# A change to a kernel

A Trainium2 kernel in raw Bass. Each change is traced through the code before it is run; then its result is given, and at the end why.

## The inputs

From the reference program:

~~~python
D_MODEL = 1024
BATCH = 1
SEQ = 512
DEPTH = 2
DEC_BATCH = 8
DEC_SEQ = 1
PAST_LEN = 2048
PAGE_SIZE = 128
N_META = 16
N_HEADS = 8
HEAD_DIM = 64
N_KV_HEADS = 4
GROUP = N_HEADS // N_KV_HEADS
ROT_DIM = HEAD_DIM // 4
ROPE_THETA = 500000.0
ATT_W = N_HEADS * HEAD_DIM
KV_W = N_KV_HEADS * HEAD_DIM
N_IDX_HEADS = 8
IDX_DIM = 64
IDX_ROT_DIM = IDX_DIM // 4
IDX_W_SCALE = (N_IDX_HEADS * IDX_DIM) ** -0.5
TOPK_MAX = 256
QBLOCK = 128
N_REC_HEADS = 4
REC_KEY_DIM = 128
REC_VAL_DIM = 128
REC_W = N_REC_HEADS * REC_KEY_DIM
REC_V = N_REC_HEADS * REC_VAL_DIM
REC_CHUNK = 64
D_FF = -(-8 * D_MODEL // (3 * 256)) * 256
EPS = 1e-6
SPLIT_SIZES = (ATT_W, KV_W, KV_W, N_IDX_HEADS * IDX_DIM, IDX_DIM, N_IDX_HEADS,
               REC_W, REC_W, REC_V, REC_V, D_MODEL, D_MODEL)
D_IN = sum(SPLIT_SIZES)
kernel_name = "meta_dsa_hgrn2_gated_hybrid_step"
_drawn_inputs = setup_inputs
def setup_inputs(seed: int = 0) -> dict:
    key = jax.random.key(seed)
    ks = jax.random.split(key, 24)
    f32 = jnp.float32
    n_pages = PAST_LEN // PAGE_SIZE
    n_pool = (DEC_BATCH * n_pages * 5) // 4
    def nrm(k, shape, scale):
        return jax.random.normal(k, shape, f32) * scale
    def gain(k, shape):
        return 1.0 + 0.01 * jax.random.normal(k, shape, f32)
    page_table = jax.random.permutation(ks[7], n_pool)[:DEC_BATCH * n_pages].reshape(DEC_BATCH, n_pages).astype(jnp.int32)
    return {
        "x_prompt": nrm(ks[0], (BATCH, SEQ, D_MODEL), 1.0),
        "x_sample": nrm(ks[1], (DEC_BATCH, DEC_SEQ, D_MODEL), 1.0),
        "cache_k": nrm(ks[2], (DEPTH, n_pool, PAGE_SIZE, N_KV_HEADS, HEAD_DIM), 1.0),
        "cache_v": nrm(ks[3], (DEPTH, n_pool, PAGE_SIZE, N_KV_HEADS, HEAD_DIM), 1.0),
        "cache_idx_k": nrm(ks[4], (DEPTH, n_pool, PAGE_SIZE, IDX_DIM), 1.0),
        "state_rec": nrm(ks[5], (DEPTH, DEC_BATCH, N_REC_HEADS, REC_KEY_DIM, REC_VAL_DIM), 0.5),
        "page_table": page_table,
        "meta_tokens": nrm(ks[6], (N_META, D_MODEL), 1.0),
        "w_in": nrm(ks[8], (DEPTH, D_MODEL, D_IN), D_MODEL ** -0.5),
        "norm_mix": gain(ks[9], (DEPTH, D_MODEL)),
        "q_norm": gain(ks[10], (DEPTH, HEAD_DIM)),
        "k_norm": gain(ks[11], (DEPTH, HEAD_DIM)),
        "lb_raw": nrm(ks[12], (DEPTH, REC_W), 0.1),
        "rec_norm": gain(ks[13], (DEPTH, REC_VAL_DIM)),
        "w_pa": nrm(ks[14], (DEPTH, ATT_W, D_MODEL), ATT_W ** -0.5),
        "w_pb": nrm(ks[15], (DEPTH, REC_V, D_MODEL), REC_V ** -0.5),
        "w_o": nrm(ks[16], (DEPTH, D_MODEL, D_MODEL), D_MODEL ** -0.5),
        "norm_ffn": gain(ks[17], (DEPTH, D_MODEL)),
        "w_gu": nrm(ks[18], (DEPTH, D_MODEL, 2 * D_FF), D_MODEL ** -0.5),
        "w_down": nrm(ks[19], (DEPTH, D_FF, D_MODEL), D_FF ** -0.5),
    }
def setup_inputs(seed=0):
    import zlib
    import numpy as np
    out = dict(_drawn_inputs(seed))
    spreads = {}
    factors = {'norm_mix': 4.014, 'q_norm': 8.0, 'k_norm': 5.218, 'rec_norm': 8.0, 'norm_ffn': 4.936}
    for name, (base, spread) in spreads.items():
        noise = np.random.default_rng([zlib.crc32(name.encode()), seed]).standard_normal(out[name].shape)
        drawn = base * np.exp(spread * noise) if base else spread * noise
        out[name] = __import__('jax').numpy.asarray(drawn.astype(out[name].dtype))
    for name, factor in factors.items():
        out[name] = (out[name] * factor).astype(out[name].dtype)
    return out
~~~

## The kernel

This version passes the check below. Parts that the changes do not touch are left out, as marked.

~~~python
def constants():
    import numpy as np
    P, T, TP = 128, 536, 528
    parts, where, at = [], {}, 0
    def add(name, a):
        nonlocal at
        full = np.zeros((P, a.shape[1]), np.float32)
        full[: a.shape[0]] = a
        where[name] = (at, a.shape[0], a.shape[1])
        parts.append(full)
        at += a.shape[1]
    i = np.arange(P)
# ... lines 13 to 49 left out
        half = 64 >> lev
# ... lines 51 to 54 left out
def build(nc, t, out):
# ... lines 56 to 61 left out
    P = 128
    DEPTH, DM, DFF = 2, 1024, 2816
    NP, NB = 512, 8
    META = 16
    TP = NP + META
    T = TP + NB
# ... lines 68 to 74 left out
    TILES = [(128 * j, min(128, TP - 128 * j)) for j in range(5)]
    TILES_ALL = TILES[:4] + [(512, 24)]
    WIDTH = [128, 256, 384, 512, 528]
    SC_AT = [0, 0, 256, 640, 1152]
# ... lines 79 to 104 left out
    BEHIND = {7: ["new_flag", ("slots", 0), ("slots", 1)], 8: [("slots", 2), ("slots", 3)], 13: [("sel_turn", 0)],
              14: [("sel_dots", 0), ("sel_turn", 1)], 15: [("sel_dots", 1), ("sel_turn", 2)],
              16: [("sel_dots", 2), ("sel_turn", 3)], 17: [("sel_dots", 3)], 18: ["sel_rows"],
              19: [("v_turn", 0), ("v_turn", 1)], 20: ["sel_probs"], 21: ["sel_pv"], 22: ["sel_swap", ("v_turn", 2)]}
    for n in sorted(BEHIND):
        items += BEHIND[n]
    BLOCKS = 20
# ... lines 112 to 118 stand in the diff
    TAILS = [7, 3, 4, 5, 6]
    BLK = [(n2, 4) for n2 in range(4)] + [(n2, j) for n2 in range(4) for j in range(4)]
    PE_AHEAD = {1: [("diagonal", 0)], 2: [("diagonal", 1)], 4: [("level", 0, 0)], 6: [("level", 1, 0)],
                7: [("level", 2, 0)], 9: [("level", 3, 0), ("level_tail", 3)], 10: [("level", 4, 0), ("level_tail", 4)],
# ... lines 123 to 154 stand in the diff
        items.append("none")
    ITEM = {name: n for n, name in enumerate(items)}
    ITEMS = len(items)
    csts, where = t["constants"], t["where"]
    ctx = ExitStack()
    with ctx:
        def sb(name, shape, dt=f32):
            return ctx.enter_context(nc.sbuf_tensor(name, shape, dt))
        def sem(name):
            return ctx.enter_context(nc.semaphore(name))
# ... lines 165 to 174 left out
        state = sb("state", [P, 4, P])
# ... lines 176 to 224 left out
        TB = T * 4
        A = place("proj_att", [P, 13, T], 0)
        PB0 = 29248
        B = place("proj_rec", [P, 16, T], PB0)
# ... lines 229 to 268 left out
        s0 = place_n("s0", [P, 2, NB, P], 0)
# ... lines 270 to 274 left out
        decayed = place("decayed", [P, 2, 512], 6 * TB + 5 * 2048)
        Asc = place("Asc", [P, 4, 512], o_v)
        v_blk = place("v_blk", [NB, NB, P], o_v + 8192)
        k_s = place("k_s", [NB, 512], o_v + 12288)
# ... lines 279 to 289 left out
        acc = [ctx.enter_context(nc.psum_tensor(f"acc{i}", [P, 2, 512], f32)) for i in range(2)]
        work = [ctx.enter_context(nc.psum_tensor(f"work{i}", [P, 1024], f32)) for i in range(2)]
# ... lines 292 to 312 left out
        rec_filled = [sem(f"rec_filled{i}") for i in range(2)]
        rec_drained = [sem(f"rec_drained{i}") for i in range(2)]
        S = {n: sem(n) for n in (
            "vector_order scalar_order gpsimd_order loads_ready x_landed x_ready par_ready squares squares_used "
# ... lines 317 to 323 stand in the diff
            "x_updated act_done hid_hi hid_lo held y_ready y_stored0 y_stored1 "
            "gate_spilled0 gate_spilled1 gate_back0 gate_back1").split()}
        NORMS = 2
        def wait(eng, name, L, per, n):
            eng.wait_ge(S[name], L * per + n)
        def hold(eng):
            eng.sem_inc(S["held"], 1)
        def slot_of(item):
            return ITEM[item] % 2
        def wait_filled(eng, L, item):
            eng.wait_ge(filled[ITEM[item] % 2], L * (ITEMS // 2) + ITEM[item] // 2 + 1)
            return work[ITEM[item] % 2][:, :]
        def wait_drained(eng, L, item):
            eng.wait_ge(drained[ITEM[item] % 2], L * (ITEMS // 2) + ITEM[item] // 2 + 2)
        def rec_full(n):
            return rec[n][0] in ("diagonal", "level")
        def rec_tile(name):
            n = REC[name]
            return work[1][:, :] if rec_full(n) else work[1][:, 512 * (n % 2):512 * (n % 2) + 512]
        def wait_rec_filled(eng, L, name):
            eng.wait_ge(rec_filled[REC[name] % 2], L * REC_ODD[REC[name] % 2] + REC[name] // 2 + 1)
            return rec_tile(name)
        def wait_rec_drained(eng, L, name):
            eng.wait_ge(rec_drained[REC[name] % 2], L * REC_ODD[REC[name] % 2] + REC[name] // 2 + 1)
        def turn_tile_of(s):
            return work[0][:, 512 * s:512 * s + 512]
# ... lines 350 to 357 stand in the diff
            def __call__(self, ins):
                ins.then_inc(self.s, 1)
                self.n += 1
            def settle(self):
# ... lines 362 to 369 left out
        def store_state(sync, L, h):
            wait(sync, "s0_ready", L, 32, 8 * h + 8)
            sync.dma_start(out[9][ds(L, 1), :, h, :, :].rearrange("l b k v -> k (l b) v"), s0[:, h % 2, :, :])\
# ... lines 373 to 375 left out
        block = ctx.enter_context(nc.Block())
        @block.sync
        def _(sync):
# ... lines 379 to 409 left out
            for L in range(DEPTH):
# ... lines 411 to 456 left out
                for h in range(4):
                    if h < 2:
                        wait_rec_filled(sync, L, ("level", 6, 1))
                        wait(sync, "tail_filled", L, 5, 5)
                        hold(sync)
# ... lines 462 to 468 stand in the diff
                        .then_inc(S[f"s0_landed{h % 2}"], 16)
                    if h == 1:
                        wait(sync, "q_decayed", L, 2, 2)
# ... lines 472 to 476 left out
                wait(sync, "state_ready", L, 20, 20)
                sync.dma_start(out[5][ds(L, 1), 0, :, :, :].rearrange("l h k v -> k (l h) v"), state[:, :, :])\
                    .then_inc(S["state_stored"], 16)
                hold(sync)
                sync.wait_ge(S["s0_stored"], L * 64 + 64)
                wait_rec_filled(sync, L, ("state", 4))
                wait_rec_filled(sync, L, ("rec_out", 4))
                hold(sync)
                gate_return(1)
                for n in range(4, 2 * KT):
                    load_merge(n)
                with sync.Fori(0, 2) as g:
                    for i in range(4):
                        load(UO + g * 4 + i, UO // 4 + g, i, cols(t["w_o"], g * 512 + i * P), KT)
# ... lines 491 to 503 left out
            for j, (r0, n) in enumerate(TILES_ALL):
# ... lines 505 to 518 left out
        def _(pool):
            pool.wait_ge(S["par_ready"], 1)
            for L in range(DEPTH):
# ... lines 522 to 572 left out
                pool.drain().then_inc(lo_done, 3)
# ... lines 574 to 584 left out
                for n in range(24):
                    rest(UB + 8 + n, n % 4, KT)
                    if 11 <= n < 19:
                        if n == 11:
                            wait(pool, "rows_ready", L, 2, 1)
# ... lines 590 to 611 left out
        def _(pe):
# ... lines 613 to 625 left out
            for L in range(DEPTH):
# ... lines 627 to 770 left out
                for j in range(1, 5):
                    r0, n = TILES[j]
# ... lines 773 to 814 left out
                def sel_dots(r):
                    ps = begin(("sel_dots", r))
                    wait_drained(pe, L, ("sel_turn", r))
                    wait(pe, "q_sel_ready", L, 4, 4)
# ... lines 819 to 841 left out
                def sel_pv():
                    ps = begin("sel_pv")
                    wait_drained(pe, L, "sel_probs")
                    pe.wait_ge(S["v_gathered"], L * 256 + 256)
# ... lines 846 to 856 left out
                def v_turn(c):
                    r0, n = TILES[c]
# ... lines 859 to 878 left out
                def qk(block):
                    n2, j = BLK[block]
                    r0, n = TILES[j]
                    for s in range(2):
                        pe.wait_ge(qk_drained[s], L * BLOCKS + block + 1)
                    hold(pe)
                    for c in range(0, WIDTH[j], 512):
                        w = min(512, WIDTH[j] - c)
                        for s in range(2):
                            p0 = 64 * s
                            key = A[p0:p0 + 64, 4 + n2 // 2, :] if 64 * (n2 % 2) == p0 else k_dup[p0:p0 + 64, n2 // 2, :]
                            mm = pe.matmul(acc[s][0:n, c // 512, 0:w], A[p0:p0 + 64, n2, r0:r0 + n], key[:, c:c + w],
# ... lines 891 to 893 left out
                def turn(block, s):
                    n2, j = BLK[block]
                    n, ps = TILES[j][1], turn_tile_of(s)
                    if L * BLOCKS + block:
                        pe.wait_ge(turn_drained[s], L * BLOCKS + block)
                        wait(pe, "pv_drained", L, BLOCKS, block)
                    wait(pe, "probs", L, 40, 2 * block + s + 1)
# ... lines 901 to 905 left out
                def pv(block):
                    n2, j = BLK[block]
                    n, ps = TILES[j][1], pv_tile()
                    for s in range(2):
                        pe.wait_ge(turn_drained[s], L * BLOCKS + block + 1)
                    hold(pe)
                    for c in range(j + 1):
                        w = min(P, WIDTH[j] - c * P)
# ... lines 914 to 919 stand in the diff
                    if n >= 2:
                        wait_rec_drained(pe, L, rec[n - 2])
                    if n >= 1 and (rec_full(n) or rec_full(n - 1)):
                        wait_rec_drained(pe, L, rec[n - 1])
                    return rec_tile(name)
                def rec_finish(mm, name):
                    mm.then_inc(rec_filled[REC[name] % 2], 1)
                def sample_turn(name):
                    ps = rec_begin(name)
                    if name == "k_sample":
                        wait(pe, "keys", L, 4, 4)
                    src = B[:, 8:12, TP:T] if name == "v_sample" else K[:, :, TP:T]
                    for h in range(4):
                        mm = transpose(ps[0:NB, h * P:(h + 1) * P], src[:, h, :])
                    rec_finish(mm, name)
                def late_v_turn(c):
                    r0, n = TILES[c]
                    ps = rec_begin(("v_turn", c))
                    for h in range(4):
                        mm = transpose(ps[0:n, h * P:(h + 1) * P], B[:, 8 + h, r0:r0 + n])
                    rec_finish(mm, ("v_turn", c))
                def diagonal(hp):
                    ps = rec_begin(("diagonal", hp))
                    wait(pe, "keys", L, 4, 4)
                    for m in range(8):
                        h, c = 2 * hp + m // 4, m % 4
                        mm = pe.matmul(ps[:, m * P:(m + 1) * P], K[:, h, c * P:(c + 1) * P], B[:, h, c * P:(c + 1) * P],
                                       start=True, stop=True)
                    rec_finish(mm, ("diagonal", hp))
                def level(lev, hp):
                    ps, at = rec_begin(("level", lev, hp)), X[lev % 3]
# ... lines 951 to 955 left out
                    rec_finish(mm, ("level", lev, hp))
                def level_tail(lev):
                    m = TAILS.index(lev)
                    if m:
                        wait(pe, "tail_drained", L, 5, m)
                    left, right = (K, B) if lev == 7 else (X[lev % 3], X[lev % 3])
                    for h in range(4):
                        mm = pe.matmul(tail_tile[:, h * 16:h * 16 + 16], left[:, h, 512:528], right[:, h, 512:528],
                                       start=True, stop=True)
                    mm.then_inc(S["tail_filled"], 1)
# ... lines 966 to 993 stand in the diff
                    if c >= 3:
                        wait_rec_drained(pe, L, ("v_turn", c))
                    for h in range(4):
                        a = Asc[:, h, c * P:(c + 1) * P] if c < 4 else Atail[:, h, :]
# ... lines 998 to 1003 stand in the diff
                        mm = pe.matmul(ps[:, h * P:(h + 1) * P], decayed[0:n, c % 2, h * P:(h + 1) * P],
# ... lines 1005 to 1011 stand in the diff
                            rec_step[step[0]](*step[1:])
                        else:
                            sample_turn(step)
# ... lines 1015 to 1017 left out
                wait_drained(pe, L, ("v_turn", 2))
                hold(pe)
                qk(0)
                for block in range(BLOCKS):
                    rec_steps(PE_AHEAD.get(block, ()))
                    if block < BLOCKS - 1:
                        qk(block + 1)
                    turn(block, 0)
                    turn(block, 1)
# ... lines 1027 to 1033 stand in the diff
                wait(pe, "tail_drained", L, 5, 5)
                wait(pe, "sample_drained", L, 4, 4)
                hold(pe)
                wait(pe, "att_hi", L, 4, 4)
                wait(pe, "att_lo", L, 4, 4)
# ... lines 1039 to 1088 left out
                if ITEM.get("none") is not None:
                    pe.wait_ge(drained[1], L * (ITEMS // 2) + ITEMS // 2)
                    hold(pe)
                    pe.drain().then_inc(filled[1], 1)
# ... lines 1093 to 1099 left out
        def _(act):
# ... lines 1101 to 1104 left out
            def gain_hi(k, gain):
                act.activation(normed[:, 0, k, :], x[:, k, :], ACT.Copy, scale=gain).then_inc(S["normed_hi"], 1)
# ... lines 1107 to 1110 left out
            act.wait_ge(S["setup"], 1)
            act.wait_ge(S["loads_ready"], 320)
            act.wait_ge(S["masks_ready"], 2)
# ... lines 1114 to 1119 left out
            act.wait_ge(S["setup"], 20)
            for L in range(DEPTH):
                so = Order(act, S["scalar_order"], L, SCA)
                def drain_to(dst, item, func=ACT.Copy, src=None, **kw):
                    ps = wait_filled(act, L, item)
                    act.activation(dst, ps if src is None else src, func, **kw).then_inc(drained[slot_of(item)], 1)
                def root(item):
                    drain_to(halves(rnorm[:, :]), item, ACT.Sqrt, pair(work[slot_of(item)]), scale=1.0 / DM, bias=eps[:, 0:1])
                def split(u, slot, q, kt=KT):
                    act.wait_ge(raw_ready[slot], L * (UNITS // 4 * 16) + q * 16 + 16)
                    act.wait_ge(unit_done, L * UNITS + u + 1)
                    act.activation(w_hi[slot % 2][:, 0:kt, :], raw[slot][:, 0:kt, :], ACT.Copy).then_inc(hi_done, 1)
# ... lines 1132 to 1147 left out
                def head_root(m):
# ... lines 1149 to 1151 left out
                    drain_to(halves(std[:, :]), ("sumsq", n), ACT.Sqrt, pair(work[slot_of(("sumsq", n))]),
# ... lines 1153 to 1166 left out
                drain_to(s_tok[:, 256:328], "sample_w", src=work[slot_of("sample_w")][0:NB, 0:72])
# ... lines 1168 to 1176 left out
                drain_to(new_tmp[:, :], "new_key_dots", ACT.Relu, work[slot_of("new_key_dots")][0:NB, 0:64])
# ... lines 1178 to 1203 left out
                act.drain().then_inc(hi_done, 3)
                drain_to(s_tok[:, 0:256], "sample_v", src=work[slot_of("sample_v")][0:NB, 0:256])
                for j, (r0, n) in enumerate(TILES_ALL):
                    drain_to(tok[0:n, j, :], ("tokens", j), src=work[slot_of(("tokens", j))][0:n, 0:584])
# ... lines 1208 to 1218 left out
                for j in range(1, 5):
                    n = TILES[j][1]
                    for h in range(8):
# ... lines 1222 to 1225 left out
                        drain_to(relu_buf(m, n, w), ("dots", j, h), ACT.Relu, work[slot_of(("dots", j, h))][0:n, 0:w])
                        if m >= 4 and m % 4 == 0:
                            rec_unit(m // 4 - 1)
                def sel_turn(r):
# ... lines 1230 to 1235 left out
                    act.activation(sel_turned[1], ps[:, 512:1024], ACT.Copy).then_inc(drained[slot_of(("sel_turn", r))], 1)
# ... lines 1237 to 1240 left out
                def behind(n):
                    for step in BEHIND.get(n, ()):
                        if step[0] == "sel_turn":
                            sel_turn(step[1])
                        if step[0] == "v_turn":
                            c = step[1]
                            drain_to(v_tok[:, c, :], step, src=work[slot_of(step)][:, 0:512])
                    if n == 19:
                        sel_exp()
                    if n == 21:
                        for h in range(4):
                            wait(act, "forget", L, 4, h + 1)
                            act.activation(log_f[:, h, :], B[:, 4 + h, 0:TP], ACT.Ln).then_inc(S["log_forget"], 1)
# ... lines 1254 to 1272 left out
                def rec_drain(dst, name, src=None):
                    ps = wait_rec_filled(act, L, name)
                    act.activation(dst, ps if src is None else src(ps), ACT.Copy).then_inc(rec_drained[REC[name] % 2], 1)
                def att_drain(block):
# ... lines 1277 to 1282 stand in the diff
                    if c == 3:
                        wait(act, "decay_sum", L, 20, 20)
                    rec_drain(v_tok[0:n, c, :], ("v_turn", c), lambda ps: ps[0:n, :])
                def level_exp(lev, half):
                    hs, w = HALVES[lev], (512 if HALVES[lev] >= 16 else TP)
# ... lines 1288 to 1291 left out
                def last_decays():
                    wait(act, "decay_sum", L, 20, 20)
                    so(act.activation(last_decay[:, :, 0:4],
                                      B[:, 4:8, 0:512].rearrange("p h (c t) -> p h c t", t=P)[:, :, :, P - 1], ACT.Exp))
                    so(act.activation(last_decay[:, :, 4:5], B[:, 4:8, TP - 1:TP], ACT.Exp))
                def key_exp(c):
                    r0, n = TILES[c]
                    wait_rec_filled(act, L, ("level", 4, 1))
                    wait(act, "tail_filled", L, 5, TAILS.index(4) + 1)
                    for h in range(4):
                        act.activation(X1[:, h, r0:r0 + n], B[:, 4 + h, r0:r0 + n], ACT.Exp, scale=-1.0,
                                       bias=B[:, 4 + h, r0 + n - 1:r0 + n]).then_inc(S["k_exp"], 1)
                def query_exp():
# ... lines 1305 to 1320 stand in the diff
                            rec_step[step[0]](*step[1:])
                        elif step == "last_decay":
                            last_decays()
                        elif step == "query_exp":
                            query_exp()
                        else:
                            rec_drain((v_s if step == "v_sample" else k_s)[:, :], step, lambda ps: ps[0:NB, :])
                for block in range(BLOCKS):
                    j = BLK[block][1]
                    n, w = TILES[j][1], WIDTH[j]
                    for s in range(2):
                        act.wait_ge(qk_drained[s], L * BLOCKS + block + 2)
                        act.activation(E[0:n, s, 0:w], E[0:n, s, 0:w], ACT.Exp, bias=row_st[0:n, s, 0:1],
                                       scale=-1.0, accum_out=row_st[0:n, s, 2:3]).then_inc(S["exps"], 1)
# ... lines 1335 to 1337 left out
                    for s in range(2):
                        wait(act, "recips", L, BLOCKS, block + 1)
                        act.activation(E[0:n, s, 0:w], E[0:n, s, 0:w], ACT.Copy, scale=row_st[0:n, s, 3:4])\
                            .then_inc(S["probs"], 1)
                    for s in range(2):
                        act.wait_ge(turn_filled[s], L * BLOCKS + block + 1)
                        ps = turn_tile_of(s)
                        if j < 4:
                            act.activation(pT[:, s, 0:j + 1, 0:n], ps[:, 0:(j + 1) * P].rearrange("p (c t) -> p c t", t=P),
                                           ACT.Copy).then_inc(turn_drained[s], 1)
                        else:
                            so(act.activation(pT[:, s, 0:4, 0:n], ps[:, 0:4 * n].rearrange("p (c t) -> p c t", t=n), ACT.Copy))
                            act.activation(pT[0:16, s, 4, 0:n], ps[0:16, 4 * n:5 * n], ACT.Copy).then_inc(turn_drained[s], 1)
                    rec_steps(ACT_BEHIND.get(block, ()))
                att_drain(BLOCKS - 1)
                wait(act, "pv_drained", L, BLOCKS, BLOCKS)
                wait(act, "att_ready", L, 4, 4)
                act.wait_ge(S["tok_stored"], L * 144 + 144)
# ... lines 1356 to 1363 stand in the diff
                def rec_square(h):
                    if h >= 2:
                        wait(act, "rec_squares_used", L, 2, h - 1)
                    act.activation(sq[:, h % 2, :], B[:, 8 + h, :], ACT.Square).then_inc(S["rec_squares"], 1)
# ... lines 1368 to 1372 left out
                drain_to(halves(std[:, :]), "rec_sums", ACT.Sqrt, pair(work[slot_of("rec_sums")]), scale=1.0 / P,
# ... lines 1374 to 1376 left out
                for h in range(4):
                    wait(act, "rec_f", L, 4, h + 1)
                    act.activation(rec_hl[:, 0, h, :], B[:, 8 + h, :], ACT.Copy).then_inc(S["rec_hi"], 1)
# ... lines 1380 to 1386 left out
                for k in range(KT):
                    split_merge(k + 10)
                    wait(act, "mixed", L, 8, k + 1)
                    act.activation(merged[:, 0, k, :], mix[:, k % 2, :], ACT.Copy).then_inc(S["merged_hi"], 1)
# ... lines 1391 to 1399 left out
                for part in range(2):
                    with act.Fori(0, HID[part] // 2) as g:
                        for e in range(2):
# ... lines 1403 to 1408 left out
                            act.activation(hidden[:, 0, ds(g * 2 + e, 1), :].rearrange("p a t -> p (a t)"), act_f[:, :],
                                           ACT.Copy).then_inc(S["hid_hi"], 1)
# ... lines 1411 to 1423 left out
            for j, (r0, n) in enumerate(TILES_ALL):
# ... lines 1425 to 1429 left out
                act.activation(y_rows[0:n, j % 2, :], work[j % 2][0:n, :], ACT.Copy).then_inc(S["y_ready"], 1)
# ... lines 1431 to 1433 left out
        def _(vec):
            TT, TS, STT = vec.tensor_tensor, vec.tensor_scalar, vec.scalar_tensor_tensor
            vec.sem_inc(S["topk"], 1)
            vec.memset(eps[:, :], EPS).then_inc(S["setup"], 1)
            vec.memset(q_idx[:, :], 0.0).then_inc(S["setup"], 1)
            vec.memset(q_sel[:, :, :, :], 0.0).then_inc(S["setup"], 1)
# ... lines 1440 to 1444 left out
            TS(page_base[:, :], pages_f[:, :], float(PAGE), 1.0, ALU.mult, ALU.add).then_inc(S["masks_ready"], 1)
            raws = params[:, 0:DEPTH, 19:23]
            TT(lb_tmp[:, 4, :], raws[:, 0, :], raws[:, 1, :], ALU.max).then_inc(S["setup"], 1)
            vec.wait_ge(S["setup"], 4)
            for l in range(2):
                TT(lb_tmp[:, l, :], raws[:, l, :], lb_tmp[:, 4, :], ALU.subtract).then_inc(S["setup"], 1)
            vec.wait_ge(S["setup"], 6)
            vec.drain().then_inc(S["masks_ready"], 1)
            vec.wait_ge(S["bounds_exp"], 1)
            TT(lb_tmp[:, 4, :], lb_tmp[:, 2, :], lb_tmp[:, 3, :], ALU.add).then_inc(S["setup"], 1)
            vec.wait_ge(S["setup"], 7)
            vec.reciprocal(lb_tmp[:, 5, :], lb_tmp[:, 4, :]).then_inc(S["setup"], 1)
            vec.wait_ge(S["setup"], 8)
            for l in range(2):
                TT(lb_tmp[:, l, :], lb_tmp[:, 2 + l, :], lb_tmp[:, 5, :], ALU.mult).then_inc(S["setup"], 1)
            vec.wait_ge(S["setup"], 10)
            TT(params[:, 0, 19:23], lb_tmp[:, 0, :], lb_tmp[:, 0, :], ALU.subtract).then_inc(S["setup"], 1)
            TT(lb_tmp[:, 4, :], lb_tmp[:, 0, :], lb_tmp[:, 1, :], ALU.add).then_inc(S["setup"], 1)
            vec.wait_ge(S["setup"], 12)
            TT(params[:, 1, 19:23], lb_tmp[:, 4, :], lb_tmp[:, 0, :], ALU.subtract).then_inc(S["setup"], 1)
            vec.wait_ge(S["setup"], 13)
            TS(params[:, 0:DEPTH, 23:27], params[:, 0:DEPTH, 19:23], -1.0, 1.0, ALU.mult, ALU.add).then_inc(S["setup"], 1)
            vec.wait_ge(S["setup"], 14)
            vec.wait_ge(S["par_ready"], 1)
            TS(page_rows_f[:, :], C("iota")[:, 0:4], 0.0, None, ALU.mult).then_inc(S["setup"], 1)
            vec.wait_ge(S["setup"], 15)
            for q in range(4):
                TS(page_rows_f[:, q:q + 1], pages_f[:, :], 4.0, float(q), ALU.mult, ALU.add).then_inc(S["setup"], 1)
            vec.wait_ge(S["setup"], 19)
# ... lines 1474 to 1484 left out
            vec.tensor_copy(mix_gain[:, :], params[:, 0, 0:KT]).then_inc(S["setup"], 1)
# ... lines 1486 to 1488 left out
            for L in range(DEPTH):
# ... lines 1490 to 1650 left out
                for j in range(1, 5):
# ... lines 1652 to 1669 left out
                    r0 = TILES[j][0]
                    tail = sc[0:n, SC_AT[j] + r0:SC_AT[j] + WIDTH[j]]
# ... lines 1672 to 1857 left out
                def make_keys():
                    wait(vec, "forget", L, 4, 4)
                    for h in range(4):
                        TS(K[:, h, :], B[:, 4 + h, :], -1.0, 1.0, ALU.mult, ALU.add).then_inc(S["keys"], 1)
                    vec.wait_ge(S["state_stored"], L * 16 + 16)
                    vec.memset(state[:, :, :], 0.0).then_inc(S["state_cleared"], 1)
                def scan(h):
                    if h == 0:
                        wait(vec, "keys", L, 4, 4)
# ... lines 1867 to 1870 left out
                def diagonal(hp):
# ... lines 1872 to 1875 left out
                    vec.copy_predicated(
                        Asc[:, 2 * hp:2 * hp + 2, :].rearrange("p h (c t) -> p (h c) t", t=P),
                        level_mask[:, 7:8, :].broadcast_to((P, 8, P)),
                        ps[:, :].rearrange("p (c t) -> p c t", t=P)).then_inc(rec_drained[REC[("diagonal", hp)] % 2], 1)
                def tail_scores(lev):
                    wait(vec, "tail_filled", L, 5, TAILS.index(lev) + 1)
                    hold(vec)
                    vec.copy_predicated(Atail[:, :, :], level_mask[0:16, lev:lev + 1, 0:16].broadcast_to((16, 4, 16)),
                                        tail_tile.rearrange("p (h t) -> p h t", t=16)).then_inc(S["tail_drained"], 1)
                def level_scores(lev, hp):
                    hs = HALVES[lev]
                    ps = wait_rec_filled(vec, L, ("level", lev, hp))
                    hold(vec)
                    late = level_mask[:, lev, :].rearrange("p (b t) -> p b t", t=2 * hs)[:, :, hs:]
                    vec.copy_predicated(
# ... lines 1891 to 1893 left out
                        .then_inc(rec_drained[REC[("level", lev, hp)] % 2], 1)
# ... lines 1895 to 1914 left out
                def decayed_keys(hp):
# ... lines 1916 to 1918 left out
                    TT(X1[:, at, :], X1[:, at, :], K[:, at, 0:TP], ALU.mult).then_inc(S["k_decayed"], 1)
                def decayed_queries(hp):
# ... lines 1921 to 1924 left out
                    TT(B[:, at, 0:TP], X2[:, at, :], B[:, at, 0:TP], ALU.mult).then_inc(S["q_decayed"], 1)
                def make_v_blk(h):
                    if h == 0:
                        wait_rec_drained(vec, L, "v_sample")
                    TT(v_blk[:, :, :], v_s[:, h * P:(h + 1) * P].unsqueeze(1).broadcast_to((NB, NB, P)),
                       C("ident")[0:8, 0:8].unsqueeze(2).broadcast_to((NB, NB, P)), ALU.mult)\
                        .then_inc(S["v_blk_ready"], 1)
                def state_step(c):
                    ps = wait_rec_filled(vec, L, ("state", c))
                    if c == 0:
                        wait(vec, "state_cleared", L, 1, 1)
                    for h in range(4):
                        if c:
                            wait(vec, "state_ready", L, 20, 4 * c - 3 + h)
                        STT(state[:, h, :], state[:, h, :], last_decay[:, h, c:c + 1], ps[:, h * P:(h + 1) * P],
                            ALU.mult, ALU.add).then_inc(S["state_ready"], 1)
                    vec.drain().then_inc(rec_drained[REC[("state", c)] % 2], 1)
# ... lines 1942 to 1953 stand in the diff
                rec_once = {"keys": make_keys}
                def rec_steps(steps):
                    for step in steps:
                        if isinstance(step, tuple):
                            rec_step[step[0]](*step[1:])
                        else:
                            rec_once[step]()
                for block in range(BLOCKS):
                    j = BLK[block][1]
                    n, w = TILES[j][1], WIDTH[j]
                    mask = sc[0:n, SC_AT[j]:SC_AT[j] + w] if j else C("causal")
                    for s in range(2):
                        vec.wait_ge(qk_filled[s], L * BLOCKS + block + 1)
                        ps = acc[s][:, :, :].rearrange("p a b -> p (a b)")
                        if block:
                            vec.wait_ge(turn_filled[s], L * BLOCKS + block)
# ... lines 1970 to 1973 left out
                    wait(vec, "exps", L, 40, 2 * block + 2)
                    vec.reciprocal(row_st[0:n, :, 3], row_st[0:n, :, 2]).then_inc(S["recips"], 1)
                    rec_steps(DVE_BEHIND.get(block, ()))
                for n in range(4):
# ... lines 1978 to 1984 stand in the diff
                hold(vec)
                def att_merge(k):
                    wait_unit(vec, L, UP + k)
# ... lines 1988 to 1990 left out
                    take(TT(halves(att_part(k)), acc[k % 2][:, :, 0:HT], halves(gate_in(0, k)), ALU.mult), k)
                for h in range(4):
                    vo(TT(B[:, 12 + h, :], B[:, 12 + h, :], B[:, 8 + h, :], ALU.mult))
# ... lines 1994 to 1999 left out
                for h in range(4):
                    ps = wait_filled(vec, L, ("rec_spread", h))
                    STT(halves(B[:, 8 + h, :]), halves(B[:, 12 + h, :]), par[:, 18:19], pair(ps), ALU.mult, ALU.mult)\
                        .then_inc(S["rec_f"], 1)
                    vec.drain().then_inc(drained[slot_of(("rec_spread", h))], 1)
                for h in range(4):
                    att_merge(h + 3)
                    wait(vec, "rec_hi", L, 4, h + 1)
                    TT(rec_hl[:, 1, h, :], B[:, 8 + h, :], rec_hl[:, 0, h, :].bitcast(f32), ALU.subtract)\
# ... lines 2009 to 2029 left out
                def x_update(k, i):
                    TT(halves(x[:, k, :]), acc[i][:, :, 0:HT], halves(x[:, k, :]), ALU.add).then_inc(taken[i], 1)
                    vec.drain().then_inc(S["x_updated"], 1)
# ... lines 2033 to 2041 left out
                for part in range(2):
                    with vec.Fori(0, HID[part]) as g:
                        wait_unit(vec, L, UG[part] + g * 2)
                        TT(halves(silu[:, :]), acc[0][:, :, 0:HT], halves(rnorm[:, :]), ALU.mult).then_inc(taken[0], 1)
# ... lines 2046 to 2050 left out
                        TT(halves(act_f[:, :]), acc[1][:, :, 0:HT], halves(silu[:, :]), ALU.mult).then_inc(taken[1], 1)
                        vec.drain().then_inc(S["act_done"], 1)
# ... lines 2053 to 2059 left out
                    if part == 0:
                        with vec.Fori(0, 4) as g:
                            for i in range(2):
                                wait_unit(vec, L, UD[part] + g * 4 + 2 * i + 1)
                                xk = x[:, ds(g * 2 + i, 1), :].rearrange("p a (b c) -> p (a b) c", b=2)
                                TT(xk, acc[i][:, :, 0:HT], xk, ALU.add).then_inc(taken[i], 1)
                                vec.drain().then_inc(S["x_updated"], 1)
# ... lines 2067 to 2071 left out
                if ITEM.get("none") is not None:
                    wait_filled(vec, L, "none")
                    hold(vec)
                    vec.drain().then_inc(drained[1], 1)
# ... lines 2076 to 2104 left out
~~~

## The check

Each version is built for the chip and then run in the instruction-level simulator with its race detector on. The run must end, and the outputs must be finite and agree with the reference within bounds. A version can fail by a data race, a semaphore race, a deadlock, NaN or inf, wrong values, a read of memory that it has not written, or a refusal by the build. The simulator fills memory that was never written with NaN and refuses most reads of bytes that still belong to an earlier tile.

## Change 1, to the kernel above

~~~diff
--- before.py
+++ after.py
@@ -112,7 +112,7 @@
     rec = ["v_sample", "k_sample", ("diagonal", 0), ("diagonal", 1), ("v_turn", 3), ("v_turn", 4)]
     rec += [("level", lev, hp) for lev in range(7) for hp in range(2)]
     for c in range(5):
-        rec += [("decayed", c), ("rec_out", c), ("state", c)] + ([("rank1", c, 0), ("rank1", c, 1)] if c < 4 else [])
+        rec += [("decayed", c), ("rec_out", c), ("state", c)]
     REC = {name: n for n, name in enumerate(rec)}
     RECS = len(rec)
     REC_ODD = [(RECS + 1) // 2, RECS // 2]
@@ -123,32 +123,36 @@
                 12: [("level", 5, 0), ("level_tail", 5)], 13: [("level", 6, 0), ("level_tail", 6)]}
     PE_AMID = {0: ["v_sample", "k_sample"], 3: [("v_turn", 3), ("v_turn", 4), ("level_tail", 7)], 4: [("level", 0, 1)],
                6: [("level", 1, 1)], 7: [("level", 2, 1)], 9: [("level", 3, 1)], 10: [("level", 4, 1)],
-               12: [("level", 5, 1)], 13: [("level", 6, 1)], 14: [("chunk", 0)], 15: [("chunk", 1), ("rec_sample", 0)],
-               16: [("rec_sample", 1)], 17: [("chunk", 2)], 18: [("chunk", 3)], 19: [("rec_sample", 2), ("rec_sample", 3)]}
-    PE_BEHIND = {14: [("rank1", 0)], 15: [("rank1", 1)], 17: [("rank1", 2)], 18: [("rank1", 3)]}
+               12: [("level", 5, 1)], 13: [("level", 6, 1)], 14: [("decayed", 0)], 15: [("decayed", 1)],
+               16: [("decayed", 2)], 17: [("decayed", 3)], 18: [("decayed", 4)]}
+    PE_BEHIND = {14: [("rec_out", 0), ("state", 0), ("rank1", 0)], 15: [("rec_out", 1), ("state", 1), ("rank1", 1)],
+                 16: [("rec_out", 2), ("state", 2), ("rank1", 2)], 17: [("rec_out", 3), ("state", 3)],
+                 18: [("rec_out", 4), ("state", 4), ("rank1", 3)]}
+    SAMPLE_OF = {15: 0, 16: 1, 18: 2, 19: 3}
     ACT_AHEAD = {3: [("exp", 0, 1)], 4: [("exp", 1, 0)], 5: [("exp", 2, 0)], 6: ["last_decay"], 8: [("exp", 4, 0)],
-                 11: [("exp", 6, 0)], 12: [("key_exp", 1)], 13: [("key_exp", 4)]}
+                 11: [("exp", 6, 0)], 12: [("key_exp", 1)], 13: [("key_exp", 4)], 15: [("rec_out", 0)],
+                 16: [("rec_out", 1)], 17: [("rec_out", 2)], 18: [("rec_out", 3)], 19: [("rec_out", 4)]}
     ACT_BEHIND = {0: ["v_sample", "k_sample"], 2: [("exp", 0, 0)], 3: [("v_turn", 3), ("v_turn", 4)], 4: [("exp", 1, 1)],
                   5: [("exp", 2, 1)], 6: [("exp", 3, 0)], 7: [("exp", 3, 1)], 8: [("exp", 4, 1)], 9: [("exp", 5, 0)],
                   10: [("exp", 5, 1)], 11: [("exp", 6, 1), ("key_exp", 0)], 12: [("key_exp", 2), ("key_exp", 3)],
-                  13: ["query_exp"], 14: [("chunk", 0)], 15: [("chunk", 1), ("rec_sample", 0)], 16: [("rec_sample", 1)],
-                  17: [("chunk", 2)], 18: [("chunk", 3)], 19: [("rec_sample", 2), ("rec_sample", 3)]}
+                  13: ["query_exp"], 14: [("decayed", 0)], 15: [("decayed", 1)], 16: [("decayed", 2)], 17: [("decayed", 3)],
+                  18: [("decayed", 4)]}
     DVE_AHEAD = {0: ["keys"], 1: [("scan", 1)], 2: [("scan", 3), ("diff", 0, 0)], 3: [("diff", 1, 0)],
                  4: [("tail", 7), ("diff", 1, 1)], 5: [("scores", 0, 1), ("diff", 2, 1)], 6: [("diff", 3, 0)],
                  7: [("scores", 1, 1), ("diff", 3, 1)], 8: [("scores", 2, 1), ("diff", 4, 1)], 9: [("diff", 5, 0)],
                  10: [("tail", 3), ("scores", 3, 1), ("diff", 5, 1)], 11: [("tail", 4), ("scores", 4, 1), ("diff", 6, 1)],
                  13: [("tail", 5), ("scores", 5, 1)],
-                 14: [("tail", 6), ("scores", 6, 1), ("decayed_queries", 0), ("decayed_queries", 1)],
-                 15: [("state", 0), ("sample_state", 0)], 16: [("state", 1), ("sample_state", 1)],
-                 18: [("state", 2), ("sample_state", 2)], 19: [("state", 3), ("sample_state", 3)]}
+                 14: [("tail", 6), ("scores", 6, 1), ("decayed_queries", 0), ("decayed_queries", 1)]}
     DVE_BEHIND = {0: [("scan", 0)], 1: [("scan", 2), ("diagonal", 0)], 2: [("diff", 0, 1), ("diagonal", 1)],
                   3: [("product", 0, 0), ("product", 0, 1)], 4: [("diff", 2, 0), ("scores", 0, 0)],
                   5: [("product", 1, 0), ("product", 1, 1)], 6: [("product", 2, 0), ("product", 2, 1), ("scores", 1, 0)],
                   7: [("diff", 4, 0), ("scores", 2, 0)], 8: [("product", 3, 0), ("product", 3, 1)],
                   9: [("product", 4, 0), ("product", 4, 1), ("scores", 3, 0)], 10: [("diff", 6, 0), ("scores", 4, 0)],
                   11: [("product", 5, 0), ("product", 5, 1)], 12: [("product", 6, 0), ("product", 6, 1), ("scores", 5, 0)],
-                  13: [("decayed_keys", 0), ("decayed_keys", 1), ("scores", 6, 0)], 14: [("v_blk", 0)], 15: [("v_blk", 1)],
-                  16: [("v_blk", 2)], 18: [("v_blk", 3)]}
+                  13: [("decayed_keys", 0), ("decayed_keys", 1), ("scores", 6, 0)], 14: [("v_blk", 0)],
+                  15: [("state", 0), ("sample_state", 0), ("v_blk", 1)], 16: [("state", 1), ("sample_state", 1), ("v_blk", 2)],
+                  17: [("state", 2)], 18: [("state", 3), ("sample_state", 2), ("v_blk", 3)],
+                  19: [("state", 4), ("sample_state", 3)]}
     items += ["rec_sums"] + [("rec_spread", h) for h in range(4)]
     items += ["norm2"]
     if len(items) % 2:
@@ -317,7 +321,7 @@
             "normed_hi normed_lo square_sum rec_acted gate_acted silu_done up_scaled qk_squares qk_normed roped dup_landed ki_dup_landed rope_landed "
             "page_rows_ready pages_gathered0 pages_gathered1 index_done dots_done topk bounds_exp x_turned "
             "weights_ready count_ready count_done list_part mask_counts slots_ready flag_ready "
-            "masks_ready setup rows_ready k_gathered0 k_gathered1 k_gathered2 k_gathered3 v_gathered exps recips probs pv_filled pv_drained keys state_cleared tail_filled tail_drained sample_filled sample_drained att_hi att_lo q_sel_ready "
+            "masks_ready setup rows_ready k_gathered0 k_gathered1 k_gathered2 k_gathered3 v_gathered exps recips probs pv_filled pv_drained keys state_cleared tail_filled tail_drained rank_filled sample_drained att_hi att_lo q_sel_ready "
             "sel_scores sel_exp sel_probs_ready sel_out att_ready tok_stored "
             "forget scores_cleared log_forget decay_sum lev_diff lev_exp lev_ready q_decayed decay_last k_exp k_decayed state_ready state_stored "
             "v_blk_ready s0_landed0 s0_landed1 s0_ready s0_stored rec_squares rec_squares_used rec_root rec_f rec_hi rec_lo mixed merged_hi merged_lo "
@@ -350,8 +354,9 @@
         def pv_tile():
             return work[0][:, 0:128]
         tail_tile = acc[0][0:16, 1, 32:96]
-        def sample_tile(h):
-            return acc[h % 2][:, 1, 32:40]
+        def rank_tile(half):
+            return acc[half][:, 1, :]
+        sample_tile = work[0][:, 128:136]
         class Order:
             def __init__(self, eng, s, L, per):
                 self.eng, self.s, self.L, self.per, self.n = eng, s, L, per, 0
@@ -462,7 +467,7 @@
                     else:
                         sync.wait_ge(S["s0_stored"], L * 64 + 16 * (h - 1))
                         hold(sync)
-                        wait(sync, "sample_filled", L, 4, h - 1)
+                        wait(sync, "pv_filled", L, BLOCKS, 14 + h)
                         hold(sync)
                     sync.dma_start(s0[:, h % 2, :, :],
                                    t["state_rec"][ds(L, 1), :, h, :, :].rearrange("l b k v -> k (l b) v"))\
@@ -914,6 +919,8 @@
                         for s in range(2):
                             mm = pe.matmul(ps[64 * s:64 * s + 64, 0:n], tok[0:w, c, 256 + n2 * 64:320 + n2 * 64],
                                            pT[0:w, s, c, 0:n], start=c == 0, stop=c == j)
+                    if block in SAMPLE_OF:
+                        mm = rec_sample(SAMPLE_OF[block])
                     mm.then_inc(S["pv_filled"], 1)
                 def rec_begin(name):
                     n = REC[name]
@@ -966,28 +973,29 @@
                 def rank1(h):
                     if h == 0:
                         wait_rec_drained(pe, L, "k_sample")
+                        wait(pe, "tail_drained", L, 5, 5)
+                    else:
+                        wait(pe, "s0_ready", L, 32, 8 * h)
+                    wait(pe, "v_blk_ready", L, 4, h + 1)
+                    hold(pe)
                     for half in range(2):
-                        ps = rec_begin(("rank1", h, half))
-                        wait(pe, "v_blk_ready", L, 4, h + 1)
-                        mm = pe.matmul(ps[:, :], k_s[:, h * P:(h + 1) * P], v_blk[:, half * 4:half * 4 + 4, :],
-                                       start=True, stop=True)
-                        rec_finish(mm, ("rank1", h, half))
+                        pe.matmul(rank_tile(half), k_s[:, h * P:(h + 1) * P], v_blk[:, half * 4:half * 4 + 4, :],
+                                  start=True, stop=True).then_inc(S["rank_filled"], 1)
                 def rec_sample(h):
-                    if h >= 2:
-                        wait(pe, "sample_drained", L, 4, h - 1)
-                    wait(pe, "tail_drained", L, 5, 5)
                     wait(pe, "s0_ready", L, 32, 8 * h + 8)
                     for b in range(NB):
-                        mm = pe.matmul(sample_tile(h)[:, b:b + 1], s0[:, h % 2, b, :], B[:, h, TP + b:TP + b + 1],
+                        mm = pe.matmul(sample_tile[:, b:b + 1], s0[:, h % 2, b, :], B[:, h, TP + b:TP + b + 1],
                                        start=True, stop=True)
-                    mm.then_inc(S["sample_filled"], 1)
-                def chunk(c):
+                    return mm
+                def chunk_decayed(c):
                     r0, n = TILES[c]
                     ps = rec_begin(("decayed", c))
                     wait(pe, "k_decayed", L, 2, 2)
                     for h in range(4):
                         mm = transpose(ps[0:n, h * P:(h + 1) * P], X1[:, h, r0:r0 + n])
                     rec_finish(mm, ("decayed", c))
+                def chunk_out(c):
+                    r0, n = TILES[c]
                     ps = rec_begin(("rec_out", c))
                     wait(pe, "q_decayed", L, 2, 2)
                     wait(pe, "state_ready", L, 20, 4 * c) if c else wait(pe, "state_cleared", L, 1, 1)
@@ -998,6 +1006,8 @@
                         pe.matmul(ps[:, h * P:h * P + n], v_tok[0:n, c, h * P:(h + 1) * P], a, start=True, stop=False)
                         mm = pe.matmul(ps[:, h * P:h * P + n], state[:, h, :], B[:, h, r0:r0 + n], start=False, stop=True)
                     rec_finish(mm, ("rec_out", c))
+                def chunk_state(c):
+                    n = TILES[c][1]
                     ps = rec_begin(("state", c))
                     wait_rec_drained(pe, L, ("decayed", c))
                     for h in range(4):
@@ -1005,7 +1015,7 @@
                                        v_tok[0:n, c, h * P:(h + 1) * P], start=True, stop=True)
                     rec_finish(mm, ("state", c))
                 rec_step = {"v_turn": late_v_turn, "diagonal": diagonal, "level": level, "level_tail": level_tail,
-                            "rank1": rank1, "rec_sample": rec_sample, "chunk": chunk}
+                            "rank1": rank1, "decayed": chunk_decayed, "rec_out": chunk_out, "state": chunk_state}
                 def rec_steps(steps):
                     for step in steps:
                         if isinstance(step, tuple):
@@ -1027,7 +1037,6 @@
                     rec_steps(PE_AMID.get(block, ()))
                     pv(block)
                     rec_steps(PE_BEHIND.get(block, ()))
-                chunk(4)
                 for name in (("state", 4), ("rec_out", 4)):
                     wait_rec_drained(pe, L, name)
                 wait(pe, "pv_drained", L, BLOCKS, BLOCKS)
@@ -1277,6 +1286,9 @@
                     n2, j = BLK[block]
                     r0, n = TILES[j]
                     wait(act, "pv_filled", L, BLOCKS, block + 1)
+                    if block in SAMPLE_OF:
+                        act.activation(B[:, 8 + SAMPLE_OF[block], TP:T], sample_tile, ACT.Copy)\
+                            .then_inc(S["sample_drained"], 1)
                     act.activation(A[:, n2, r0:r0 + n], pv_tile()[:, 0:n], ACT.Copy).then_inc(S["pv_drained"], 1)
                 def late_v_drain(c):
                     n = TILES[c][1]
@@ -1305,16 +1317,15 @@
                     wait_rec_filled(act, L, ("level", 5, 1))
                     wait(act, "tail_filled", L, 5, TAILS.index(5) + 1)
                     act.activation(X2[:, :, :], B[:, 4:8, 0:TP], ACT.Exp).then_inc(S["decay_last"], 1)
-                def chunk_drains(c):
+                def decayed_drain(c):
+                    n = TILES[c][1]
+                    rec_drain(decayed[0:n, c % 2, :], ("decayed", c), lambda ps: ps[0:n, :])
+                def out_drain(c):
                     r0, n = TILES[c]
-                    rec_drain(decayed[0:n, c % 2, :], ("decayed", c), lambda ps: ps[0:n, :])
                     rec_drain(B[:, 8:12, r0:r0 + n], ("rec_out", c),
                               lambda ps: ps.rearrange("p (h t) -> p h t", t=P)[:, :, 0:n])
-                def sample_drain(h):
-                    wait(act, "sample_filled", L, 4, h + 1)
-                    act.activation(B[:, 8 + h, TP:T], sample_tile(h), ACT.Copy).then_inc(S["sample_drained"], 1)
-                rec_step = {"exp": level_exp, "key_exp": key_exp, "v_turn": late_v_drain, "chunk": chunk_drains,
-                            "rec_sample": sample_drain}
+                rec_step = {"exp": level_exp, "key_exp": key_exp, "v_turn": late_v_drain, "decayed": decayed_drain,
+                            "rec_out": out_drain}
                 def rec_steps(steps):
                     for step in steps:
                         if isinstance(step, tuple):
@@ -1356,8 +1367,6 @@
                 hold(act)
                 for n in range(4):
                     act.activation(att_hl[:, 0, n, :], A[:, n, :], ACT.Copy).then_inc(S["att_hi"], 1)
-                    if n == 1:
-                        chunk_drains(4)
                 wait(act, "sample_drained", L, 4, 4)
                 wait_rec_drained(act, L, ("rec_out", 4))
                 wait_rec_drained(act, L, ("rec_out", 3))
@@ -1942,12 +1951,12 @@
                 def sample_state(c):
                     vec.wait_ge(S[f"s0_landed{c % 2}"], L * 32 + 16 * (c // 2) + 16)
                     for half in range(2):
-                        ps = wait_rec_filled(vec, L, ("rank1", c, half))
+                        wait(vec, "rank_filled", L, 8, 2 * c + half + 1)
+                        ps = rank_tile(half)
                         for m in range(4):
                             b = 4 * half + m
                             STT(s0[:, c % 2, b, :], s0[:, c % 2, b, :], B[:, 4 + c, TP + b:TP + b + 1],
                                 ps[:, m * P:(m + 1) * P], ALU.mult, ALU.add).then_inc(S["s0_ready"], 1)
-                        vec.drain().then_inc(rec_drained[REC[("rank1", c, half)] % 2], 1)
                 rec_step = {"scan": scan, "diagonal": diagonal, "diff": level_diff, "product": level_product,
                             "scores": level_scores, "tail": tail_scores,
                             "decayed_keys": decayed_keys, "decayed_queries": decayed_queries, "v_blk": make_v_blk, "state": state_step, "sample_state": sample_state}
@@ -1978,7 +1987,6 @@
                     wait(vec, "att_hi", L, 4, n + 1)
                     TT(att_hl[:, 1, n, :], A[:, n, :], att_hl[:, 0, n, :].bitcast(f32), ALU.subtract)\
                         .then_inc(S["att_lo"], 1)
-                state_step(4)
                 wait(vec, "sample_drained", L, 4, 4)
                 wait_rec_drained(vec, L, ("rec_out", 4))
                 wait_rec_drained(vec, L, ("rec_out", 3))
~~~

### Trace

1. The diff in order:
- `rec` loses the `rank1` entries.
- The step tables split `chunk` into `decayed`/`rec_out`/`state`, move work between blocks, and add `SAMPLE_OF`.
- Semaphore `sample_filled` becomes `rank_filled`.
- `sample_tile(h)` in `acc` becomes `rank_tile(half) = acc[half][:, 1, :]` and `sample_tile = work[0][:, 128:136]`.
- The sync load of `s0` waits on `pv_filled`.
- `pv` appends `rec_sample`.
- `rank1`, `rec_sample` and the chunk functions are rewritten.
- The tail `chunk(4)`, `chunk_drains(4)` and `state_step(4)` move into the block tables.
- ACT `att_drain` drains the sample.
- `sample_state` reads `rank_tile` and loses a drain.

2. Numbering of `rec`. Indices 0 to 5 are the first six and 6 to 19 the levels; then decayed c = 20+3c, rec_out c = 21+3c, state c = 22+3c, up to 34. `RECS` = 35, so `REC_ODD` = [18, 17]. The last even entry is 34: 34//2+1 = 18. The last odd is 33: 17. PE issue order must follow the numbers. Block 14 gives 20, 21, 22; block 15 gives 23, 24, 25; block 16 gives 26, 27, 28; block 17 gives 29, 30, 31; block 18 gives 32, 33, 34. The order matches, and layer 1 starts on the right counts.

3. Can `rec_drained` increments by ACT and DVE race? Even entries are drained by ACT (20), DVE (22), ACT (24, 26), DVE (28), ACT (30, 32), DVE (34). `if n >= 2: wait_rec_drained(pe, L, rec[n - 2])` precedes each fill, and every drain waits on its own fill, so increments of one parity are chained. Entry 20 also waits for 19, a full-width level.

4. Is there a cycle in the blocks? PE 14: decayed 0, pv, rec_out 0 (needs 19 drained, DVE ahead 14), state 0 (needs 20 drained, ACT behind 14), rank1 0 (needs `v_blk_ready` 1, DVE behind 14). None needs a later PE step. PE 15: decayed 1 needs 21 drained, which is ACT ahead 15 and already filled. pv 15 then calls rec_sample 0, needing `s0_ready` 8; DVE behind 15 runs state 0 and sample_state 0, whose inputs were issued in PE 14, after `recips` was already raised. No wait points back to pv 15. PE behind 15: rec_out 1 needs 22 drained (DVE behind 15), state 1 needs 23 drained (ACT behind 15), rank1 1 needs `s0_ready` 8 and `v_blk_ready` 2, both DVE behind 15.

5. Block 18: decayed 4 needs 30 drained, ACT ahead 18. pv 18 needs `s0_ready` 24, DVE behind 18, with `rank_filled` 6 from PE behind 16. rec_out 4 needs 31 drained, DVE behind 18; state 4 needs 32, ACT behind 18; rank1 3 needs `v_blk_ready` 4, DVE behind 18. Block 19: rec_sample 3 needs `s0_ready` 32 from DVE behind 19, with `rank_filled` 8 and state 4 from PE behind 18. ACT ahead 19 drains rec_out 4. The exact place of the ahead calls is in left-out lines; placed anywhere within their block before `probs`, the needed fills precede them.

6. Does `rank_tile` collide with scores or tails? `qk` reaches index 1 of `acc` only when `WIDTH[j]` exceeds 512, i.e. j = 4, blocks 0 to 3 of `BLK`. From block 4 on, qk and its DVE readers stay in index 0, a different 2 KiB bank. `tail_tile` is in `acc[0]` index 1, and rank1 0 holds `wait(pe, "tail_drained", L, 5, 5)`. The tile is 512 fp32, one bank exactly, and v_blk's half is 4*128 = 512 columns. The Trainium skill's PSUM page makes the hazard bank × quadrant, not address; two halves sit in `acc[0]` and `acc[1]`, so DVE reading half 0 while PE fills half 1 is safe.

7. Reuse of `rank_tile`: rank1 h waits `s0_ready` 8*h, when all eight STTs of head h-1, its readers, have finished. This replaces the removed `vec.drain()`. After the blocks PE has passed `s0_ready` 32 in rec_sample 3, so later `acc` users follow the last read too. `rank_filled` has PE as its only producer, 8 a layer, matching `2 * c + half + 1`.

8. v_blk overwritten too early? `v_blk` 1 follows sample_state 0 in DVE behind 15, and that waits `rank_filled` 2, both matmuls that read v_blk. The same holds in lists 16 (after sample_state 1) and 18 (after sample_state 2). Closed by list order.

9. Sample tile in `work[0]`, columns 128:136, shares its bank with pv (0:128) and turn 0 (0:512). rec_sample comes after pv's wait on `turn_drained` and after pv's accumulation groups are complete. Its `start=True` clears bits over the bank; the Trainium skill's PSUM page says bits, not data, and no open group remains, so pv's values stand. `pv_filled` is raised by the last sample matmul, and matmuls complete in order.

10. Can turn block+1 overwrite the sample before ACT reads it? turn waits `pv_drained` for the previous block. ACT issues the sample copy, then the `A` copy that raises `pv_drained`. The Trainium skill calls ACT's queue strict FIFO, which alone speaks of issue. The existing j = 4 drain has the same form: `so(act.activation(pT[:, s, 0:4, 0:n], ...))`, then the second copy alone raises `turn_drained`, and PE then reads the first one's pT under that count. The race detector accepts that relation in the passing version, so the new pair is ordered the same way. The consumer of `B[:, 8 + h, TP:T]` still waits `sample_drained` 4.

11. `s0` reload: h = 2 waits `pv_filled` 16, i.e. blocks 0 to 15, which includes sample 0 in block 15; h = 3 waits 17, which includes sample 1 in block 16. `s0_stored` still guards the store. The load for head 2 is needed only in DVE 18, so no cycle arises. The call sites of `store_state` are left out.

12. Other buffers. `decayed[c % 2]`: the drain for c = 2 waits on fill 26, issued after state 0 (22) on PE. `state`: state_step c waits fill of state c, issued after rec_out c read it; rec_out c waits `state_ready` 4*c. `Atail`, read by rec_out 4, lost the tail wait of rec_sample, but rank1 0 performs it in block 14 on the same queue. STT reads one PSUM input only. Visible uses of `sample_filled` are all gone, and `rec_sample` is bound before `pv` is called.

13. Nothing met leads to a failure. The riskiest new access is the ACT copy out of `sample_tile`, in the bank that turn block+1 rewrites; `wait(pe, "pv_drained", L, BLOCKS, block)`, raised by ACT's next copy, closes it. The remaining doubt is in the left-out call sites. The forecast is that it passes.

Verdict before the run: it passes the check (chance of passing: 85 in 100).

### Result

The version failed with a data race.

~~~text
RaceCondition: Single-core race (core 0)
WRITE(normed_49) without proper synchronization with prior op READ(s0_85) which is PE instruction #3173, but this WRITE is only synchronized with PE instructions through #3156. The current op is SDMA packets on HWDGE queue of SP (qSPDynamicHW) engines 0,1,2,3,4,5,6,7,8,9,10,11,12,13,14,15 (#94 on engine 0).
Prior Instruction I-5951 :  PE Matmult wait:S[s0_ready]>=32 out=[dt.float32@work0_set+128:[[1024, 128], [1, 1]]] in=[dt.float32@proj_rec_51_set+2136:[[8576, 128], [1, 1]], dt.float32@s0_85_set+1024:[[2048, 128], [1, 128]]] start_tensor_calc=True stop_tensor_calc=True tile_size=(128, 128) tile_position=(0, 0) 
Current Instruction I-365 :  SP DMACopy out=[dt.float32@normed_49_set:[[8576, 128], [536, 8], [1, 536]]] in=[dt.float32@gate_scratch_set+536:[[1072, 128], [137216, 8], [1, 536]]] queue=qSPDynamicHW mode=Copy oob_is_err=True cce_op=AluOpType.bypass single_packet=False ant_dge_precooked=True  update:S[gate_back1]+=16
~~~

## Trying a fix

The SP copy that raises `gate_back1`, from `gate_return(1)`, writes `normed`, which shares bytes with `s0`. PE #3173 reads those bytes: `s0_ready` >= 32 is 8*3+8, `proj_rec` offset 2136 is 3*536+528, so it is `rec_sample(3)` at b = 0. The copy is ordered only after PE #3156. Its printed waits are `s0_stored`, a store's completion, and the fills of `("state", 4)` and `("rec_out", 4)`. Formerly `chunk(4)` followed block 19, so those fills came after every sample read. The new `PE_BEHIND[18]` raises them one block before `pv(19)` runs `rec_sample(3)`. SP needs the end of that read: `pv_filled` at `BLOCKS`, raised by its last matmul. Moving chunk 4 back would undo the change. ACT's and DVE's printed tails already wait for `sample_drained` 4.

~~~diff
--- before.py
+++ after.py
@@ -487,4 +487,5 @@
                 wait_rec_filled(sync, L, ("state", 4))
                 wait_rec_filled(sync, L, ("rec_out", 4))
+                wait(sync, "pv_filled", L, BLOCKS, BLOCKS)
                 hold(sync)
                 gate_return(1)
~~~

Count L*20+20 of `pv_filled` comes from the last matmul of `rec_sample(3)`, so the copy follows every sample read. PE alone raises this count, in order, so later increments are safe. `pv(19)` needs `s0` loads that SP issued earlier and nothing from `gate_return(1)`, so no cycle shows. What remains is a second race behind the first, in left-out lines or in layer 1, such as another writer relying on the old position of chunk 4. Chance of passing: 85 in 100.

The patched version passed the check.

The run confirms that the sample reads now come before the copy; layer 1 and the left-out lines ran under the same check, and the patched version was not run on a chip. The patch cures the fault and keeps the whole change. It makes `gate_return(1)`, and the SP loads queued behind it, wait for the end of `pv(19)`. Moving chunk 4 back would have undone only that part of the change; the split of the other chunks and the new sample and rank tiles would have stayed.

## Why change 1 failed

The rule, from the message, is that a write needs synchronization with the prior read of the same bytes. `s0_stored` covers the stores and, through `s0_ready`, the updates that they waited for, but not the reads of `s0` in `rec_sample(3)`.

Before the change, PE's queue order supplied the rest: `rec_sample` 2 and 3 stood in `PE_AMID[19]`, ahead of the matmuls that fill `("state", 4)`.

A chip is exposed too: engines synchronize only through semaphores, and no printed wait puts this copy after the reads in `rec_sample(3)`, so gate data could replace head 3's state before PE reads it (not run).

The trace in hindsight. No step visited the second use of the `s0` bytes on SP. Step 11 checked the reloads, noted that the call sites of `store_state` are left out, then stopped before the printed lines `sync.wait_ge(S["s0_stored"], L * 64 + 64)`, `wait_rec_filled(sync, L, ("state", 4))` and `gate_return(1)`. A wait for the stores to finish, just before a DMA, suggests that `s0` is about to be overwritten, although the placement of `normed` and the body of `gate_return` are not printed.

Step 5 held the other half: state 4 comes "from PE behind 18" and rec_sample 3 in block 19. It used that order only to exclude a cycle. Asking what a wait on state 4 had covered would have shown the loss.

Step 12's list of other buffers asked about waits removed with a block, as for `Atail`, but not about unchanged waits whose meaning shifted. Step 10 also leaned on an accepted form in the passing code instead of a stated rule. The patched version keeps that pair and the check accepted it. Step 13 placed the remaining doubt in left-out call sites, while the SP waits and the PE tables that decide the failure were printed. The recounted indices of steps 2 to 5 hold.

To carry over. When a change moves work on one engine's queue, take every unchanged wait on a semaphore that this engine raises and list which reads and writes, issued before the raising instruction, it used to cover by order. One that is now issued after that instruction must, where the conflicting access is on another engine, be ordered before it in another way: by a chain of waits that already covers it or by a new wait.
